# A change to a kernel

A Trainium2 kernel in raw Bass. Each change is traced through the code before it is run; then its result is given, and at the end why.

## The inputs

From the reference program:

~~~python
D_MODEL = 1024
BATCH = 1
SEQ = 1024
DEPTH = 1
MEM_LEN = 256
MIX_WIDTH = D_MODEL
GDN_HEADS = 4
GDN_HEAD_DIM = 128
GDN_WIDTH = GDN_HEADS * GDN_HEAD_DIM
CFM_WIDTH = MIX_WIDTH - GDN_WIDTH
GDN_SHORT_CONV = 4
CHUNK = 64
CFM_KERNEL = 31
XATTN_HEADS = 4
XATTN_HEAD_DIM = D_MODEL // XATTN_HEADS
D_FF = 2816
FFN_CONV = 3
EPS = 1e-6
IN_COLS = 4 * GDN_WIDTH + 2 * GDN_HEADS + 2 * CFM_WIDTH
HG_HEADS = 8
HG_DK = 128
HG_DV = D_MODEL // HG_HEADS
HG_CHUNK = 64
RET_HEADS = 8
RET_DV = D_MODEL // RET_HEADS
RET_DK = RET_DV // 2
RET_CHUNK = 128
ROPE_BASE = 10000.0
HG_Q = HG_HEADS * HG_DK
HG_V = HG_HEADS * HG_DV
RET_Q = RET_HEADS * RET_DK
RET_V = RET_HEADS * RET_DV
SPLITS = [HG_Q, HG_Q, HG_V, HG_V, RET_Q, RET_Q, RET_V, RET_V, D_MODEL, D_MODEL]
D_IN = sum(SPLITS)
_drawn_inputs = setup_inputs
def setup_inputs(seed=0):
    out = dict(first_inputs(seed))
    for name, value in second_inputs(seed + 1).items():
        if name != "x":
            out[name + "_2"] = value
    return out
def setup_inputs(seed=0):
    import zlib
    import numpy as np
    out = dict(_drawn_inputs(seed))
    spreads = {}
    factors = {'cfm_ln_b': 4.79,
     'ffn_conv_b': 4.028,
     'norm_g_2': 7.528,
     'b_ada_2': 7.663,
     'hg_lb_logits_2': 8.0,
     'hg_norm_g_2': 8.0,
     'ret_norm_g_2': 8.0}
    for name, (base, spread) in spreads.items():
        noise = np.random.default_rng([zlib.crc32(name.encode()), seed]).standard_normal(out[name].shape)
        drawn = base * np.exp(spread * noise) if base else spread * noise
        out[name] = __import__('jax').numpy.asarray(drawn.astype(out[name].dtype))
    for name, factor in factors.items():
        out[name] = (out[name] * factor).astype(out[name].dtype)
    return out
~~~

## The kernel

This version passes the check below. Parts that the changes do not touch are left out, as marked.

~~~python
from contextlib import ExitStack
import numpy as np
import concourse.bass as bass
from concourse import mybir
F32 = mybir.dt.float32
F32R = mybir.dt.float32r
I32 = mybir.dt.int32
ACT = mybir.ActivationFunctionType
ALU = mybir.AluOpType
AX_X = mybir.AxisListType.X
P = 128
D = 1024
T = 1024
NT = T // P
NK = D // P
MEM = 256
NM = MEM // P
STRIP = 2048
SC = STRIP // NK
HALF = STRIP // 2
WC = 2 * SC
EPS = 1e-6
GH, GD = 4, 128
# ... lines 24 to 29 left out
FF = 2816
FT = FF // P
FTAPS = 3
FG = FT // 2
LEVELS = 7
HH = 8
RDK = 64
N_K, N_V = D // SC, D // SC
N_CFM = 2 * CW // SC
N_GATE = GW // WC
N_QKV = 3 * GW // SC
# ... lines 41 to 47 stand in the diff
ADA_PARTS = NK // 2
N_HT = 2 * D // SC
N_HI = D // WC
# ... lines 51 to 53 left out
MEM_STRIPS = [("k", j) for j in range(N_K)] + [("v", j) for j in range(N_V)]
DURING_DELTA, _a = [], 0
for _r, _n in enumerate(ADA_JOBS[1:]):
# ... lines 57 to 69 stand in the diff
    FIRST_STRIP[_name] = len(HALVES)
    if _name in RINGS:
        _ring, _since = RINGS[_name], len(SLOT)
# ... lines 73 to 81 stand in the diff
NSTRIPS, NHALVES = len(HALVES), sum(HALVES)
SPLIT_STRIPS = [j for j in range(NSTRIPS) if PART_AT[j] is not None]
Z_HI, Z_RQ, Z_RK, Z_RV, Z_HZ, Z_GA, Z_GB, Z_RZ = 0, 1024, 1536, 2048, 3072, 4096, 5120, 6144
ZW = 7168
class Steps:
    def __init__(self, sem, names, ahead=1, base=0):
        self.sem, self.names, self.n, self.ahead = sem, names.split(), len(names.split()), ahead
        self.next, self.base = 0, base
    def start(self, eng):
        eng.sem_inc(self.sem, self.ahead * self.n)
    def at(self, name, rnd):
        return (rnd + self.ahead) * self.n + (self.names.index(name) + 1 + self.base)
    def done(self, ins, *names):
        for name in names:
            assert self.names[self.next] == name, (self.names[self.next], name)
            self.next = (self.next + 1) % self.n
        ins.then_inc(self.sem, len(names))
def after(eng, steps, name, rnd, back=0):
    eng.wait_ge(steps.sem, steps.at(name, rnd) - back * steps.n)
def prior(eng, steps, name, rnd):
    if rnd >= 0:
        after(eng, steps, name, rnd)
def build(nc, d, out):
    ctx = ExitStack()
    with ctx:
        base = (nc.sbuf_base + 63) // 64 * 64
        top = {"at": base}
        def place(name, shape, dt=F32, at=None):
            at = top if at is None else at
            size = int(np.prod(shape[1:])) * 4
            t = nc.alloc_sbuf_tensor_at(name, shape, dt, offset=at["at"])
            at["at"] += (size + 63) // 64 * 64
            return t
        def sem(name):
            return ctx.enter_context(nc.semaphore(name))
# ... lines 117 to 133 left out
        w_raw = place("w_raw", [P, STRIP])
        w_hi = [place(f"w_hi{s}", [P, HALF], F32R) for s in range(4)]
        w_lo = [place(f"w_lo{s}", [P, HALF], F32R) for s in range(4)]
        act_hi_at = top["at"]
        act_hi = place("act_hi", [P, NK, T], F32R)
        act_lo = place("act_lo", [P, NK, T], F32R)
        ab_at = top["at"]
        ab = place("ab", [P, NT, 2 * GH])
# ... lines 142 to 153 left out
        pp = [ctx.enter_context(nc.psum_tensor(f"pp{i}", [P, 1024], F32)) for i in range(4)]
        def bank(b):
            return pp[b // 2][:, (b % 2) * 512:(b % 2) * 512 + 512]
# ... lines 157 to 164 left out
        w_loaded = [sem(f"w_loaded{h}") for h in range(2)]
        w_split, w_ready, w_used = sem("w_split"), sem("w_ready"), sem("w_used")
# ... lines 167 to 177 left out
        def mixed(x, l, pair=None):
            sz, whole = 1 << l, x[:, :, :]
# ... lines 180 to 185 left out
        def weights_ready(pe, j):
            pe.wait_ge(w_ready, halves_ready(j, HALVES[j]))
        def columns(w, j, k, c, n):
            per = 2 * NK // HALVES[j] // 2
            at = k % per * (HALF // per) + c
            return w[SLOT[PART_AT[j] + k // per]][:, at:at + n]
        freed = [0, 0]
# ... lines 193 to 200 stand in the diff
            ins.then_inc(w_used, 1)
        def product_T(pe, j, mt, dst, n=T, frees=True, acts=None, cols=P):
            hn = min(n, 512)
            high, low = acts or (act_hi, act_lo)
            for k in range(NK):
                for w, both in ((w_hi, (high, low)), (w_lo, (high,))):
                    for a in both:
                        for h in range(n // hn):
# ... lines 209 to 213 left out
                            if frees:
                                begin(last)
                                frees = False
            return last
        def product_rows(pe, j, t, dst, n=WC, first=False, final=False, acts=None, ks=range(NK)):
            high, low = acts or (act_hi, act_lo)
            per = NK // HALVES[j]
            for k in ks:
                if first and k % per == 0:
                    pe.wait_ge(w_ready, halves_ready(j, k // per + 1))
# ... lines 224 to 234 left out
        BLOCK_ONE = ("front", "mixin", "gdn", "mix", "norm_mix", "xq", "xattn", "xo")
        GATE_ONLY = ("hg", "ret", "close")
        class Stage:
            barrier = True
            tables = False
            def __init__(self, name, pe="", act="", dve="", ahead=1, start=None):
# ... lines 241 to 243 left out
                self.acts = Steps(sem(name + "_act"), act, ahead) if act else None
# ... lines 245 to 248 left out
            def buf(self, name, shape, dt=F32):
                t = place(self.name + "_" + name, shape, dt, self.at)
                end = sbuf_end if self.name in BLOCK_ONE else mod_at + 2 * D * 4 if self.name in GATE_ONLY else mod_at
# ... lines 252 to 259 left out
        def sem_steps(name, names):
            return Steps(sem(name), names, 0)
        def carried_on(earlier, names, rounds):
            return Steps(earlier.sem, names, 0, earlier.base + (rounds + earlier.ahead) * earlier.n)
# ... lines 264 to 275 left out
        class ResidualNorm:
# ... lines 277 to 309 left out
            def first(self, act, t):
                F = self.F
                F.done(act.activation(self.sq[:, :], self.y[:, t, :], ACT.Square, accum_out=self.small[:, t, 0:1]), "ssy")
                after(act, F, "ssy", t)
                F.done(act.activation(self.small[:, t, 1:2], self.small[:, t, 0:1], ACT.Sqrt, bias=EPS, scale=1.0 / D), "rty")
            def second(self, act, t):
                S = self.S
                after(act, self.G, "x1", t)
                act.dma_start(x_s[t * P:(t + 1) * P, :], self.y[:, t, :]).then_inc(norm_kept[t], 16)
                if t + self.slots < NT:
                    self.load(act, t + self.slots)
                S.done(act.activation(self.sq[:, :], self.y[:, t, :], ACT.Square, accum_out=self.small[:, t, 3:4]), "ssx")
                after(act, S, "ssx", t)
                S.done(act.activation(self.small[:, t, 4:5], self.small[:, t, 3:4], ACT.Sqrt, bias=EPS, scale=1.0 / D), "rtx")
            def part(self, x, t, i):
                return x[:, 4 * i:4 * i + 4, t * P:(t + 1) * P]
# ... lines 326 to 358 left out
                N.done(dve.scalar_tensor_tensor(xn, self.y[:, t, :], self.small[:, t, 5:6], self.gx[:, :], ALU.mult, ALU.mult), "xn")
# ... lines 360 to 362 left out
            def low(self, dve, t):
                for i in range(2):
                    after(dve, self.H, f"hi{i}", t)
                    self.L.done(dve.tensor_tensor(self.part(act_lo, t, i), self.turned(t, i), self.part(act_hi, t, i).bitcast(F32), ALU.subtract), f"lo{i}")
# ... lines 367 to 373 left out
        def product_half(pe, j, mt, dst, h, frees=False):
# ... lines 375 to 382 left out
        class ProductNorm(Stage):
            barrier = False
            HT = NT // 2
# ... lines 386 to 423 left out
            def act(self, act):
                R, HT = self.norm, self.HT
# ... lines 426 to 512 left out
        def taps(dve, V, name, rnd, dst, src, w, n, bias=None, amid=None):
# ... lines 514 to 559 left out
            def slot(self, u):
                return u % self.SLOTS if u < NT else self.SLOTS + u - NT
# ... lines 562 to 615 left out
                def first(k, h):
                    j = FIRST_STRIP["cfm"] + k
                    if h == 0:
                        weights_ready(pe, j)
                    return product_half(pe, j, 0, self.mixin.dst(k)[:, h * 512:(h + 1) * 512], h, frees=(k == 0 and h == 0))
# ... lines 621 to 649 left out
                def low(u):
                    after(dve, A, f"hi{u}", 0)
                    V.done(dve.tensor_tensor(self.target(False, u), self.turned(u), self.target(True, u).bitcast(F32), ALU.subtract), f"lo{u}")
# ... lines 653 to 726 left out
                def source(c):
                    after(act, self.glus, f"glu{c}", 0)
                    if c:
                        after(act, self.longs, f"tap{c - 1}.{CTAPS - 1}", 0)
                    A.done(act.activation(pp[3][:, :], self.glu[c][:, :], ACT.Copy), f"src{c}")
# ... lines 732 to 771 left out
                def done(last):
                    last.then_inc(self.made, 1)
# ... lines 774 to 851 left out
        def recip_sqrt_refine(dve, A, V, name, rnd, m, y, tmp, extra=1.0):
# ... lines 853 to 937 left out
            def four(self, b):
                return bank(b).rearrange("p (h e) -> p h e", h=GH)
# ... lines 940 to 1596 left out
        class Attention(Stage):
            def __init__(self, queries):
# ... lines 1599 to 1605 left out
                self.exps = Steps(sem("xattn_exps"), "e0 e1 e2 e3")
                self.lows = Steps(sem("xattn_lows"), "lo")
# ... lines 1608 to 1641 left out
            def act(self, act):
# ... lines 1643 to 1645 left out
                def exps(t):
                    after(act, V, "neg", t)
                    if t >= 2:
                        after(act, PE, "pT", t - 2)
                    for h in range(XH):
                        self.exps.done(act.activation(self.p[t % 2][:, h, :], self.score_psum(t)[:, h * MEM:(h + 1) * MEM], ACT.Exp, scale=XD ** -0.5,
                                                      bias=self.st[:, t % 2, 1, h:h + 1], accum_out=self.st[:, t % 2, 2, h:h + 1]), f"e{h}")
# ... lines 1653 to 1662 left out
            def dve(self, dve):
# ... lines 1664 to 1680 left out
                for t in range(NT):
                    if t + 1 < NT:
                        softmax(t + 1)
                    after(dve, A, "hi", t)
                    self.lows.done(dve.tensor_tensor(act_lo[:, :, t * P:(t + 1) * P], pp[2][:, :].rearrange("p (m n) -> p m n", m=NK),
                                                     act_hi[:, :, t * P:(t + 1) * P].bitcast(F32), ALU.subtract), "lo")
# ... lines 1687 to 1718 stand in the diff
                self.y = place("ffn_y", [P, NT, D], F32, later)
                self.gates_at = later["at"]
                pieces = [act_hi_at + 4 * T * k + 2 * T for k in range(NK // 2)] + [act_hi_at + 4 * T * (NK + k) + 2 * T for k in range(NK // 2)]
                wide = [P, T // 2]
                self.graw = [at(f"graw{n}", wide, pieces[n]) for n in range(4)]
# ... lines 1724 to 1745 stand in the diff
                spare = {"at": spare_at}
                x = [place(f"ffn_x{s}", [P, D], F32, spare) for s in range(2)]
                sq, gy = place("ffn_sq", [P, D], F32, spare), place("ffn_gy", [P, D], F32, spare)
                assert spare["at"] <= late_end
                self.at["at"] = self.gates_at + 16 * 4 * 512
# ... lines 1751 to 1806 stand in the diff
                act.wait_ge(w_loaded[r % 2], (r // 2 + 1) * 16)
                act.wait_ge(w_used, USED_BEFORE[q])
                self.down_cast.done(act.activation(w_hi[SLOT[q]][:, :], w_raw[:, r % 2 * HALF:(r % 2 + 1) * HALF], ACT.Copy), "cast")
            def split_down(self, pool, j):
                for i in range(2):
                    r, q = RAW_AT[j] + i, PART_AT[j] + i
                    after(pool, self.down_cast, "cast", 2 * (j - FIRST_STRIP["down"]) + i)
                    pool.tensor_tensor(w_lo[SLOT[q]][:, :], w_raw[:, r % 2 * HALF:(r % 2 + 1) * HALF], w_hi[SLOT[q]][:, :].bitcast(F32), ALU.subtract).then_inc(w_ready, 1)
            def piece(self, x, n):
                return x[n % len(x)][:, :]
            def pe(self, pe):
# ... lines 1818 to 1821 left out
                for i, (r, m) in enumerate(parts):
                    weights_ready(pe, U + r)
                    product_half(pe, U + r, m, pp[2 * r + m][:, 0:512], 0, frees=(i == 0))
                    R.turn(pe, NT // 2 + i)
# ... lines 1826 to 1877 stand in the diff
                    pe.wait_ge(w_ready, halves_ready(FIRST_STRIP["down"] + n // 2, n % 2 + 1))
                    after(pe, self.gls, "lo", n)
                def down(n, u, frees=None):
# ... lines 1881 to 1883 left out
                    for a, b in ((0, 0), (0, 1), (1, 0)):
                        for h in range(2):
                            last = pe.matmul(pp[u][:, h * 512:(h + 1) * 512], g[a][:, u * P:(u + 1) * P], w[b][:, h * 512:(h + 1) * 512],
                                             start=(k == 0 and a == 0 and b == 0), stop=(k == FT - 1 and a == 1))
                            if frees is not None:
                                frees(last)
                                frees = None
                    return last
                for n in range(last_two):
                    c, k = n // FT, n % FT
                    piece_ready(n)
                    for u, t in enumerate(FCHUNKS[c]):
# ... lines 1896 to 1905 stand in the diff
                    if k < FT - 1:
                        self.down_used.done(last, "used")
                for n in range(2):
# ... lines 1909 to 1919 left out
                else:
                    after(eng, self.down_made, "made", FCHUNKS[c][-1])
            def released(self, pe):
# ... lines 1923 to 1937 stand in the diff
                def store(r):
                    after(act, V, "g", r)
                    act.dma_start(hid_s[r * P:(r + 1) * P, :], self.cb[r % 2][:, :]).then_inc(self.hid_stored[r % 2], 16)
                def load(n):
                    if n < len(FCHUNKS) * FT:
# ... lines 1943 to 1946 left out
                        act.dma_start(self.piece(self.graw, n), hid_s[k * P:(k + 1) * P, n // FT * (T // 2):(n // FT + 1) * (T // 2)]).then_inc(self.hid_loaded[n % 4], 16)
                def high(n):
                    if n < len(FCHUNKS) * FT:
                        act.wait_ge(self.hid_loaded[n % 4], self.loaded_before + 16 * (n // 4 + 1))
                        if n >= 2:
                            self.used(act, n - 2)
                        self.ghs.done(act.activation(self.piece(self.gh, n), self.piece(self.graw, n), ACT.Copy), "hi")
# ... lines 1954 to 1998 stand in the diff
                    if c and k == 0:
                        for t in FCHUNKS[c - 1]:
# ... lines 2001 to 2010 left out
                    elif n == 10:
                        for s in range(2):
                            act.wait_ge(self.hid_stored[s], self.stored_before + 16 * FT // 2)
# ... lines 2014 to 2019 left out
                def first(t):
                    after(act, self.kept, "kept", t)
                    N_.first(act, t)
# ... lines 2023 to 2034 left out
            def keep(self, act, t):
                c = [t in tiles for tiles in FCHUNKS].index(True)
# ... lines 2037 to 2061 stand in the diff
                        after(dve, V, "g", r - 1)
                    taps(dve, V, which, r, dst[:, :], sides(r, which)[:, :], lambda k: col(r, which, k), FTAPS, bias=col(r, which, FTAPS))
                def gated(r):
# ... lines 2065 to 2133 stand in the diff
                    if n and n + 1 < len(FCHUNKS) * FT:
                        low(n + 1)
                    if n == 1:
                        conv(FT - 1, "b")
                    elif n == 2:
                        gated(FT - 1)
                    if c == 1 and k == 0:
                        dve.wait_ge(mod_loaded, 16)
                    if c:
                        for what, t in {1: ((N_.scale, 0),), 3: ((N_.scale, 1),), 5: ((N_.normalise, 0), (N_.scale, 2)), 7: ((N_.normalise, 1), (N_.scale, 3)),
                                        9: ((N_.normalise, 2),), 11: ((N_.normalise, 3),)}.get(k, ()):
# ... lines 2145 to 2147 left out
        class HgInputs(Stage):
# ... lines 2149 to 2169 left out
            def exps(self, act):
                act.wait_ge(self.prep, 2)
                act.activation(self.lb[:, 2:4, :], self.lb[:, 2:4, :], ACT.Exp).then_inc(self.prep, 1)
            def first(self, dve):
                lb = self.lb
                dve.wait_ge(self.loaded, 16)
                dve.tensor_tensor(lb[:, 4, :], lb[:, 0, :], lb[:, 1, :], ALU.max).then_inc(self.prep, 1)
                dve.wait_ge(self.prep, 1)
                dve.tensor_tensor(lb[:, 2:4, :], lb[:, 0:2, :], lb[:, 4:5, :].broadcast_to((P, 2, NK)), ALU.subtract).then_inc(self.prep, 1)
            def second(self, dve):
                lb = self.lb
                dve.wait_ge(self.prep, 3)
                dve.tensor_tensor(lb[:, 5, :], lb[:, 2, :], lb[:, 3, :], ALU.add).then_inc(self.prep, 1)
                dve.wait_ge(self.prep, 4)
                dve.reciprocal(lb[:, 5, :], lb[:, 5, :]).then_inc(self.prep, 1)
                dve.wait_ge(self.prep, 5)
                dve.tensor_tensor(lb[:, 6, :], lb[:, 2, :], lb[:, 5, :], ALU.mult).then_inc(self.prep, 1)
                dve.wait_ge(self.prep, 6)
                dve.tensor_scalar(lb[:, 7, :], lb[:, 6, :], -1.0, 1.0, ALU.mult, ALU.add).then_inc(self.prep, 1)
# ... lines 2189 to 2194 left out
            def pe(self, pe):
                R = self.prev.norm
                for j in range(2 * self.JOBS):
                    h, m = j // NK % 2, j % NK
                    strip = FIRST_STRIP["hf_hq"] + j // 2
# ... lines 2200 to 2211 left out
            def act(self, act):
# ... lines 2213 to 2218 left out
                def store(j, dst, src, done):
                    h, m = j // NK % 2, j % NK
                    act.dma_start(hT_s[dst, m * P:(m + 1) * P, h * 512:(h + 1) * 512], src[j % 4][:, :]).then_inc(done[j % 4], 16)
# ... lines 2222 to 2233 left out
                def silu(j):
                    after(act, self.made, "tile", j + self.JOBS)
                    act.wait_ge(self.qst[j % 4], 16 * (j // 4))
                    self.qs.done(act.activation(self.q[j % 4][:, :], bank(2 * (j % 4)), ACT.Silu), "q")
                    after(act, self.qs, "q", j)
                    store(j, 0, self.q, self.qst)
# ... lines 2240 to 2504 left out
                def halves(x, sz):
                    return x.rearrange("p h n -> p (h n)").rearrange("p (b two n) -> p b two n", two=2, n=sz)
# ... lines 2507 to 2807 left out
        class Closing(Stage):
            HT = NT // 2
# ... lines 2810 to 2890 left out
                def store(t):
                    after(act, self.ndve, "xn", t)
                    act.dma_start(out[t * P:(t + 1) * P, :], self.y[:, t, :]).then_inc(self.stored, 16)
# ... lines 2894 to 2926 left out
            def pe(self, pe):
# ... lines 2928 to 2936 left out
                for k in range(N_GB * self.HT):
                    strip, t = k // self.HT, k % self.HT
# ... lines 2939 to 2950 left out
                for half in range(2):
                    for strip, t in self.out_units(half):
# ... lines 2953 to 2956 left out
                        if k >= 4:
                            pe.wait_ge(self.gated, k - 3)
# ... lines 2959 to 2962 left out
            def dve(self, dve):
# ... lines 2964 to 2982 left out
                def low(t):
                    after(dve, self.highs, "hi", t)
                    self.lows.done(tt(act_lo[:, :, t * P:(t + 1) * P], pp[t % 2][:, :].rearrange("p (h e) -> p h e", h=NK),
                                      act_hi[:, :, t * P:(t + 1) * P].bitcast(F32), ALU.subtract), "lo")
                def add(k, half, strip, t):
# ... lines 2988 to 2992 left out
                    tt(tmp, bank(4 + k % 4), mod[:, 2 * D + strip * WC:2 * D + (strip + 1) * WC], ALU.mult).then_inc(self.gated, 1)
                    if k % (N_OUT * self.HT) == 0:
                        dve.wait_ge(self.x_loaded[half], 16)
                    dve.wait_ge(self.gated, k + 1)
                    tt(y, y, tmp, ALU.add).then_inc(self.added, 1)
                def norm(t):
# ... lines 2999 to 3001 left out
                    self.ndve.done(dve.scalar_tensor_tensor(self.y[:, t, :], self.y[:, t, :], self.small[:, t, 2:3], self.gx[:, :], ALU.mult, ALU.mult), "xn")
# ... lines 3003 to 3026 left out
        front = Front()
        mixin = MixIn()
        delta = DeltaRule(mixin)
        front.mixin, delta.front = mixin, front
        mix = ProductNorm("mix", FIRST_STRIP["out"], d["x"], rows[2], rows[1])
        delta.fill, mix.source, mix.begun = mix, delta, NT // 2
# ... lines 3033 to 3035 left out
        ffn = Ffn(START2, xo, (front, mixin, delta))
# ... lines 3037 to 3042 left out
        block = ctx.enter_context(nc.Block())
        @block.sync
        def _(sp):
            front.load_norm(sp)
            for r in range(NHALVES):
                h = r % 2
                if r == 1:
                    sp.wait_ge(front.loaded[0], 16)
                elif r == 2:
                    sp.wait_ge(front.loaded[NT // 2 - 1], 16)
# ... lines 3053 to 3055 left out
                sp.wait_ge(w_ready, r + 1)
                sp.dma_start(w_raw[:, h * HALF:(h + 1) * HALF], d["weights"][r]).then_inc(w_loaded[h], 16)
        @block.gpsimd
        def _(pool):
            pool.sem_inc(w_ready, 2)
            copies = 0
            for j in SPLIT_STRIPS:
                if j == FIRST_STRIP["cfm"] + 1:
                    after(pool, front.vn, f"xn{NT // 2 - 1}", 0)
                elif j == FIRST_STRIP["out"]:
                    delta.move_mem(pool)
                    delta.add_tiles(pool)
                    pool.wait_ge(w_ready, halves_ready(j, 0))
                elif j == FIRST_STRIP["out"] + 2:
                    pool.wait_ge(delta.last_dve, 2)
# ... lines 3071 to 3079 stand in the diff
                for i in range(HALVES[j]):
                    r, q = RAW_AT[j] + i, PART_AT[j] + i
                    h, s = r % 2, SLOT[q]
                    raw, hi, lo = w_raw[:, h * HALF:(h + 1) * HALF], w_hi[s][:, :], w_lo[s][:, :]
                    pool.wait_ge(w_loaded[h], (r // 2 + 1) * 16)
                    if USED_BEFORE[q]:
                        pool.wait_ge(w_used, USED_BEFORE[q])
                    copies += 1
                    pool.tensor_copy(hi, raw).then_inc(w_split, 1)
                    pool.wait_ge(w_split, copies)
                    pool.tensor_tensor(lo, raw, hi.bitcast(F32), ALU.subtract).then_inc(w_ready, 1)
        @block.tensor
        def _(pe):
# ... lines 3093 to 3102 left out
        def _(act):
# ... lines 3104 to 3114 left out
        def _(dve):
# ... lines 3116 to 3123 left out
def shape_constants():
    f = np.float32
    i = np.arange(P)
    low = np.zeros((P, LEVELS, P), f)
    up = np.zeros((P, LEVELS, P), np.int32)
# ... lines 3129 to 3142 left out
        for half in range(2):
# ... lines 3144 to 3153 left out
def weight_stream(w):
# ... lines 3155 to 3172 left out
    for name, _ in DURING_DELTA:
# ... lines 3174 to 3176 left out
        for half in range(2):
            out += [*strips(w[m][0], 0, N_Q)] if m == "xa_w_q" else [*wide(w[m][0], 0, N_OUT)]
    up, down = w["ffn_w_up"][0], w["ffn_w_down"][0]
    for r in range(FT):
        out += [*strips(np.concatenate([up[:, r * P:(r + 1) * P], up[:, FF + r * P:FF + (r + 1) * P]], axis=1), 0, 1)]
    for _ in FCHUNKS:
        out += [*down.reshape(FT, P, D)]
    hq, hf, hi, hz, rq, rk, rv, rz, ga, gb = np.cumsum([0, D, D, D, D, 512, 512, D, D, D])
# ... lines 3185 to 3188 left out
    for half in range(2):
# ... lines 3190 to 3226 left out
~~~

## The check

Each version is built for the chip and then run in the instruction-level simulator with its race detector on. The run must end, and the outputs must be finite and agree with the reference within bounds. A version can fail by a data race, a semaphore race, a deadlock, NaN or inf, wrong values, a read of memory that it has not written, or a refusal by the build. The simulator fills memory that was never written with NaN and refuses most reads of bytes that still belong to an earlier tile.

## Change 1, to the kernel above

~~~diff
--- before.py
+++ after.py
@@ -41,7 +41,6 @@
 N_AB = 1
 N_OUT = D // WC
 N_Q = D // SC
-FPLAIN = 3
 FCHUNKS = ((0, 1, 2, 3), (4, 5, 6, 7))
 N_DOWN = len(FCHUNKS) * FG
 N_ADA = 3 * D // SC
@@ -57,13 +56,13 @@
     DURING_DELTA += [(f"mem{_r}", 1)] * (_r < len(MEM_STRIPS)) + [(f"ada{_j}", 1) for _j in range(_a, _a + _n)]
     _a += _n
 ORDER = [("cfm", N_CFM), ("ab", N_AB), ("qkv", N_QKV), ("gate", N_GATE), *DURING_DELTA,
-         ("out", 1), ("out_rest", 2 * N_OUT - 1), ("q", 2 * N_Q), ("o", 2 * N_OUT), ("up", FPLAIN), ("up_seven", FT - FPLAIN), ("down", N_DOWN), ("hf_hq", 2 * N_HT),
+         ("out", 1), ("out_rest", 2 * N_OUT - 1), ("q", 2 * N_Q), ("o", 2 * N_OUT), ("up", FT), ("down", N_DOWN), ("hf_hq", 2 * N_HT),
          ("z", N_HI + N_Z), ("gb_late", N_GB), ("out2", 2 * N_OUT)]
 WIDE = ("gate", "out", "out_rest", "o", "z", "gb_late", "out2")
 UNSPLIT = [name for name, _ in DURING_DELTA]
 FIRST_STRIP = {}
 RINGS = {"cfm": (0, 1, 2, 3), "out": (0, 1, 2, 3), "out_rest": (0, 1, 2, 3, 4, 5), "up": (2, 3, 0, 1), "z": (4, 5, 0, 1, 2, 3)}
-HALVES, SLOTS, RAW_AT, PART_AT = [], [], [], []
+HALVES, RAW_AT, PART_AT = [], [], []
 SLOT, USED_BEFORE = [], []
 _ring, _since, _held = RINGS["cfm"], 0, {}
 for _name, _n in ORDER:
@@ -73,9 +72,8 @@
     for _ in range(_n):
         RAW_AT.append(sum(HALVES))
         HALVES.append(4 if _name in WIDE else 2)
-        SLOTS.append(0 if _name in UNSPLIT else 4 if _name == "up_seven" else HALVES[-1])
         PART_AT.append(None if _name in UNSPLIT else len(SLOT))
-        for _ in range(SLOTS[-1]):
+        for _ in range(0 if _name in UNSPLIT else HALVES[-1]):
             SLOT.append(_ring[(len(SLOT) - _since) % len(_ring)])
             USED_BEFORE.append(_held.get(SLOT[-1], 0))
             _held[SLOT[-1]] = len(SLOT)
@@ -193,8 +191,8 @@
         def begin(ins):
             done = SPLIT_STRIPS[freed[0] - 1]
             freed[0] += 1
-            if freed[0] > 1 and SLOTS[done] > freed[1]:
-                ins.then_inc(w_used, SLOTS[done] - freed[1])
+            if freed[0] > 1 and HALVES[done] > freed[1]:
+                ins.then_inc(w_used, HALVES[done] - freed[1])
             freed[1] = 0
         def release(ins):
             freed[1] += 1
@@ -1687,32 +1685,15 @@
         class Ffn(Stage):
             barrier = False
             NORMS = NT // 2
-            X_, Z_, W_ = (4, 5), 6, 7
-            BLOCKS = "A11 S2 S1 S3 A12 A22 S4"
             def __init__(self, start, prev, before):
                 super().__init__("ffn", start=start)
                 self.prev = prev
                 def at(name, shape, where, dt=F32):
                     return place("ffn_" + name, shape, dt, {"at": where})
-                half = [P, NK // 2, T // 2]
-                size = 4 * NK // 2 * T // 2
-                end = start + 6 * size
-                names = ("T2", "T3", "T4")
-                self.T = {n: [at(f"{n}{p}", half, start + (2 * i + k) * size, F32R) for k, p in enumerate(("hi", "lo"))] for i, n in enumerate(names)}
-                self.raw = {n: at(f"{n}raw", half, start + (2 * i + 1) * size) for i, n in enumerate(names)}
-                self.r12, self.r22 = at("r12", half, end), at("r22", half, end + size)
-                self.T["T1"] = [at(f"T1{p}", half, end + (2 + k) * size, F32R) for k, p in enumerate(("hi", "lo"))]
-                self.raw["T1"] = at("T1raw", half, end + 3 * size)
-                rest = {"at": end}
-                self.ua, self.ub = place("ffn_ua", [P, T], F32, rest), place("ffn_ub", [P, T], F32, rest)
-                self.s1, self.u2, self.u3 = (place(f"ffn_{n}", [P, T // 2], F32, rest) for n in ("s1", "u2", "u3"))
-                assert rest["at"] <= end + 2 * size
-                tail = {"at": end + 4 * size}
                 spare = {"at": spare_at}
                 self.ca, self.cb = place("ffn_ca", [P, T], F32, spare), [place(f"ffn_cb{s}", [P, T], F32, spare) for s in range(2)]
-                self.S = [place(f"ffn_S{n}", [P, NK // 2 * P], F32, tail if n < 2 else spare) for n in range(4)]
                 assert spare["at"] <= late_end
-                tail["at"] += 192
+                tail = {"at": start + 4 * NT * D + 16 * 4 * 512}
                 self.w = place("ffn_w", [P, 2 * FT, FTAPS + 1], F32, tail)
                 assert tail["at"] <= sbuf_end
                 later = {"at": start}
@@ -1724,22 +1705,16 @@
                 self.gh = [at(f"gh{n}", wide, pieces[4 + n], F32R) for n in range(2)]
                 self.gl = [at(f"gl{n}", wide, pieces[6 + n], F32R) for n in range(2)]
                 front, mixin, delta = before
-                self.first = carried_on(delta.fs, "a0 b0 a1 b1 a2 b2", 4)
-                self.prods = carried_on(delta.ps, "p1 p6 p5 p7 p2 p4 p3", NT)
+                self.first = carried_on(delta.fs, "a0 b0 a1 b1", 4)
+                self.prods = carried_on(delta.ps, "a b", NT)
                 self.down_made = carried_on(front.pn, "made", 1)
                 self.down_used = carried_on(delta.is_, "used", NT)
-                self.halves = carried_on(front.an, "T1 T2 T4 T3", 1)
-                self.outs = carried_on(delta.pa, "s1 c11", NT)
                 self.silus = carried_on(delta.oa, "silu", NT)
-                self.casts = carried_on(delta.ia, self.BLOCKS, NT)
                 self.down_cast = carried_on(mixin.an, "cast", 1)
                 self.kept = carried_on(delta.fa, "kept", 4)
                 self.ghs = sem_steps("ffn_ghs", "hi")
-                self.tsum = carried_on(front.vn, "r12 T1a T1 r22 T2 T4a T4 lo2 lo1 T3 lo3 lo4", 1)
-                self.comb = carried_on(delta.iv, "u2 u3 c22 c21 c12", NT)
                 self.taps = carried_on(delta.ov, "a0 a1 a2 b0 b1 b2 g", NT)
                 self.gls = carried_on(delta.fv, "lo", 4)
-                self.wsum, self.blocks = sem_steps("ffn_wsum", "S1 S2 S3 S4"), sem_steps("ffn_blocks", self.BLOCKS)
                 self.loaded = sem("ffn_loaded")
                 self.hid_stored, self.stored_before = mixin.stored, 16 * 6
                 self.hid_loaded, self.loaded_before = front.loaded, 16 * NT // front.SLOTS
@@ -1751,56 +1726,6 @@
                 self.norm = ResidualNorm(self, self.y, x_s, None, rows[5],
                                          lambda t: ((0, 1), (2, 3), (0, 1), (4, 5), (1, 3), (5, 7), (1, 3), (5, 7))[t], (x, None, sq, gy, mod[:, D:2 * D]), shift=mod[:, 0:D])
                 assert self.at["at"] <= mod_at
-            def strip(self, i):
-                return FIRST_STRIP["up_seven"] + i
-            def slot(self, i, name):
-                n = self.BLOCKS.split().index(name)
-                return PART_AT[self.strip(i)] + n // 2, n % 2
-            def block(self, w, i, name):
-                q, part = self.slot(i, name)
-                return w[SLOT[q]][:, part * HALF // 2:(part + 1) * HALF // 2]
-            def part(self, half, m):
-                return w_raw[:, half * HALF:(half + 1) * HALF].rearrange("p (k m n) -> p k m n", k=NK // 2, m=2)[:, :, m, :]
-            def four(self, x):
-                return x.rearrange("p (k n) -> p k n", k=NK // 2)
-            def source(self, name):
-                return {"A11": self.part(0, 0), "A12": self.part(1, 0), "A22": self.part(1, 1), "S1": self.four(self.S[0][:, :]),
-                        "S2": self.four(self.S[1][:, :]), "S3": self.four(self.S[2][:, :]), "S4": self.four(self.S[3][:, :])}[name]
-            def cast(self, act, i, *names):
-                j = self.strip(i)
-                for name in names:
-                    q, _ = self.slot(i, name)
-                    if name == "A11":
-                        act.wait_ge(w_loaded[0], (RAW_AT[j] // 2 + 1) * 16)
-                    elif name in ("A12", "A22"):
-                        act.wait_ge(w_loaded[1], (RAW_AT[j] // 2 + 1) * 16)
-                    else:
-                        after(act, self.wsum, name, i)
-                    act.wait_ge(w_used, USED_BEFORE[q])
-                    self.casts.done(act.activation(self.four(self.block(w_hi, i, name)), self.source(name), ACT.Copy), name)
-            def split_seven(self, pool, j):
-                i, tt = j - FIRST_STRIP["up_seven"], pool.tensor_tensor
-                A11, A21, A12, A22 = (self.part(h, m) for h in range(2) for m in range(2))
-                S1, S2, S3, S4 = (self.four(x[:, :]) for x in self.S)
-                if i == 0:
-                    after(pool, self.prev.norm.N, "xn", NT - 1)
-                else:
-                    after(pool, self.blocks, "S4", i - 1)
-                for half in range(2):
-                    pool.wait_ge(w_loaded[half], (RAW_AT[j] // 2 + 1) * 16)
-                self.wsum.done(tt(S1, A21, A22, ALU.add), "S1")
-                after(pool, self.wsum, "S1", i)
-                self.wsum.done(tt(S2, S1, A11, ALU.subtract), "S2")
-                self.wsum.done(tt(S3, A11, A21, ALU.subtract), "S3")
-                after(pool, self.wsum, "S2", i)
-                self.wsum.done(tt(S4, A12, S2, ALU.subtract), "S4")
-                after(pool, self.wsum, "S4", i)
-                for name in self.BLOCKS.split():
-                    after(pool, self.casts, name, i)
-                    self.blocks.done(tt(self.four(self.block(w_lo, i, name)), self.source(name), self.four(self.block(w_hi, i, name)).bitcast(F32), ALU.subtract), name)
-                    if name in ("A11", "A22"):
-                        after(pool, self.blocks, name, i)
-                        pool.sem_inc(w_ready, 1)
             def cast_down(self, act, m):
                 j, i = FIRST_STRIP["down"] + m // 2, m % 2
                 r, q = RAW_AT[j] + i, PART_AT[j] + i
@@ -1826,52 +1751,11 @@
                 R.ready(pe, 1)
                 for i, (r, m) in enumerate(parts):
                     self.first.done(product_half(pe, U + r, m, pp[2 * r + m][:, 512:1024], 1, frees=(i == 2)), f"{'ab'[m]}{r}")
-                for m in range(2):
-                    after(pe, V, "ab"[m] + "2", 0)
-                    weights_ready(pe, U + 2)
-                    self.first.done(product_T(pe, U + 2, m, pp[m], frees=(m == 0)), "ab"[m] + "2")
-                high, low = 0, 512
-                def product(i, name, dst, block, acts, start, stop, frees=None):
-                    after(pe, self.blocks, block, i)
-                    hi, lo = self.block(w_hi, i, block), self.block(w_lo, i, block)
-                    for k in range(NK // 2):
-                        for w, a in ((hi, acts[0]), (hi, acts[1]), (lo, acts[0])):
-                            last = pe.matmul(bank(dst), w[:, k * P:(k + 1) * P], a[:, k, :], start=(start and k == 0 and w is hi and a is acts[0]),
-                                             stop=(stop and k == NK // 2 - 1 and w is lo), skip_group_check=True)
-                            if frees is not None:
-                                frees(last)
-                                frees = None
-                    self.prods.done(last, name)
-                def plain(k, h):
-                    return tuple(x[:, k * NK // 2:(k + 1) * NK // 2, h * T // 2:(h + 1) * T // 2] for x in (act_hi, act_lo))
-                def whole(x):
-                    return tuple(part[:, :, :] for part in x)
-                for i in range(FT - FPLAIN):
-                    X = self.X_[i % 2]
-                    if i == 0:
-                        after(pe, V, "b2", 1)
-                    prior(pe, self.outs, "c11", i - 2)
-                    product(i, "p1", X, "A11", plain(0, 0), True, True, frees=begin)
-                    prior(pe, self.comb, "c21", i - 1)
-                    if i == 0:
-                        after(pe, self.tsum, "lo2", 0)
-                    product(i, "p6", self.Z_, "S2", whole(self.T["T2"]), True, True)
-                    prior(pe, self.comb, "c12", i - 1)
-                    if i == 0:
-                        after(pe, self.tsum, "lo1", 0)
-                    product(i, "p5", self.W_, "S1", whole(self.T["T1"]), True, True, frees=release)
-                    if i == 0:
-                        after(pe, self.tsum, "lo3", 0)
-                    after(pe, self.comb, "u2", i)
-                    product(i, "p7", self.Z_, "S3", whole(self.T["T3"]), False, True)
-                    after(pe, self.outs, "s1", i)
-                    product(i, "p2", X, "A12", plain(1, 0), False, True, frees=release)
-                    if i == 0:
-                        after(pe, self.tsum, "lo4", 0)
-                    after(pe, self.comb, "u3", i)
-                    product(i, "p4", self.Z_, "A22", whole(self.T["T4"]), False, True)
-                    after(pe, self.comb, "c22", i)
-                    product(i, "p3", self.W_, "S4", plain(1, 1), False, True, frees=release)
+                for r in range(2, FT):
+                    for m in range(2):
+                        after(pe, V, "ab"[m] + "2", r - 2)
+                        weights_ready(pe, U + r)
+                        self.prods.done(product_T(pe, U + r, m, pp[2 * (r % 2) + m], frees=(m == 0)), "ab"[m])
                 N_ = self.norm
                 last_two = len(FCHUNKS) * FT - 2
                 def piece_ready(n):
@@ -1896,10 +1780,9 @@
                         if k == 0 and c:
                             after(pe, self.kept, "kept", FCHUNKS[c - 1][u])
                         elif k == 0 and u < 2:
-                            after(pe, V, "b2", 2)
+                            after(pe, V, "b2", FT - 2)
                         elif k == 0:
-                            after(pe, self.outs, "c11", FT - FPLAIN - 1)
-                            after(pe, self.comb, "c12", FT - FPLAIN - 1)
+                            after(pe, V, "b2", FT - 1)
                         last = down(n, u, (begin, release)[n % 2] if u == 0 else None)
                         if k == FT - 1:
                             self.down_made.done(last, "made")
@@ -1923,15 +1806,11 @@
                 after(pe, self.kept, "kept", NT - 1)
             def act(self, act):
                 V, R, N_ = self.taps, self.prev.norm, self.norm
-                SEVEN = FT - FPLAIN
                 for t in range(NT // 2, NT):
                     R.high(act, t)
                 act.dma_start(self.w[:, :, :], d["ffn_cols"]).then_inc(self.loaded, 16)
                 self.bounds.load(act)
                 R.settled(act)
-                def halves(name, step):
-                    after(act, self.tsum, step, 0)
-                    self.halves.done(act.activation(self.T[name][0][:, :, :], self.raw[name][:, :, :], ACT.Copy), name)
                 def silu(r):
                     after(act, V, "a2", r)
                     self.silus.done(act.activation(self.ca[:, :], self.ca[:, :], ACT.Silu), "silu")
@@ -1954,45 +1833,19 @@
                 def cast_down(m):
                     if m < len(FCHUNKS) * FT:
                         self.cast_down(act, m)
-                halves("T1", "T1")
-                halves("T2", "T2")
-                silu(0)
-                self.bounds.exps(act)
-                halves("T4", "T4")
-                store(0)
-                halves("T3", "T3")
-                self.cast(act, 0, "A11", "S2", "S1", "S3")
-                silu(1)
-                store(1)
-                for i in range(SEVEN):
-                    r, more = FPLAIN + i, i + 1 < SEVEN
-                    if i == 0:
-                        self.cast(act, 0, "A12", "A22")
-                    self.cast(act, i, "S4")
-                    after(act, self.prods, "p1", i)
-                    if i:
-                        after(act, self.comb, "c21", i - 1)
-                    self.outs.done(act.activation(self.s1[:, :], bank(self.X_[i % 2]), ACT.Copy), "s1")
-                    if more:
-                        self.cast(act, i + 1, "A11", "S2")
-                    else:
+                for r in range(FT - 1):
+                    silu(r)
+                    if r == 0:
+                        self.bounds.exps(act)
+                    store(r)
+                    if r == FT - 3:
                         for n in range(4):
                             load(n)
                         cast_down(0)
-                    silu(r - 1)
-                    if more:
-                        self.cast(act, i + 1, "S1", "S3")
-                    else:
+                    elif r == FT - 2:
+                        cast_down(1)
                         high(0)
                         high(1)
-                        cast_down(1)
-                    after(act, self.prods, "p2", i)
-                    after(act, V, "a2", r - 1)
-                    self.outs.done(act.activation(self.ua[:, 0:T // 2], bank(self.X_[i % 2]), ACT.Copy), "c11")
-                    store(r - 1)
-                    if more:
-                        self.cast(act, i + 1, "A12", "A22")
-                    else:
                         cast_down(2)
                 for n in range(len(FCHUNKS) * FT):
                     c, k = n // FT, n % FT
@@ -2037,25 +1890,19 @@
                 after(act, self.down_made, "made", t)
                 self.kept.done(act.activation(self.y[:, t, :], pp[t - FCHUNKS[c][0]][:, :], ACT.Copy), "kept")
             def dve(self, dve):
-                V, R, N_, C, S = self.taps, self.prev.norm, self.norm, self.comb, self.tsum
-                SEVEN, tt = FT - FPLAIN, dve.tensor_tensor
+                V, R, N_, tt = self.taps, self.prev.norm, self.norm, dve.tensor_tensor
                 R.settled(dve)
                 dve.wait_ge(self.loaded, 16)
                 def sides(r, which):
-                    if r < FPLAIN:
-                        return pp[2 * (r % 2) + "ab".index(which)]
-                    return {"a": self.ua, "b": self.ub}[which]
+                    return pp[2 * (r % 2) + "ab".index(which)]
                 def col(r, which, k):
                     return self.w[:, r + "ab".index(which) * FT, k:k + 1]
                 def conv(r, which):
                     dst = self.ca if which == "a" else self.cb[r % 2]
-                    if r < FPLAIN:
+                    if r < 2:
                         after(dve, self.first, f"{which}{r}", 0)
-                    elif which == "a":
-                        after(dve, C, "c12", r - FPLAIN)
-                        after(dve, self.outs, "c11", r - FPLAIN)
                     else:
-                        after(dve, C, "c21", r - FPLAIN)
+                        after(dve, self.prods, which, r - 2)
                     if which == "b" and r >= 2:
                         dve.wait_ge(self.hid_stored[r % 2], self.stored_before + 16 * (r // 2))
                     if which == "a" and r:
@@ -2065,69 +1912,19 @@
                     after(dve, self.silus, "silu", r)
                     after(dve, V, "b2", r)
                     V.done(tt(self.cb[r % 2][:, :], self.ca[:, :], self.cb[r % 2][:, :], ALU.mult), "g")
-                def combine(i, name):
-                    s1, z, w, n = self.s1[:, :], bank(self.Z_), bank(self.W_), T // 2
-                    after(dve, self.prods, {"u2": "p6", "u3": "p7", "c22": "p5", "c21": "p4", "c12": "p3"}[name], i)
-                    if name == "u2":
-                        after(dve, self.outs, "s1", i)
-                    elif name == "c22":
-                        after(dve, C, "u3", i)
-                    elif name == "c12":
-                        after(dve, C, "u2", i)
-                    a, b, dst = {"u2": (s1, z, self.u2[:, :]), "u3": (s1, z, self.u3[:, :]), "c22": (self.u3[:, :], w, self.ub[:, n:T]),
-                                 "c21": (s1, z, self.ub[:, 0:n]), "c12": (self.u2[:, :], w, self.ua[:, n:T])}[name]
-                    C.done(tt(dst, a, b, ALU.add), name)
-                def plain(x, k, h):
-                    return x[:, k * NK // 2:(k + 1) * NK // 2, h * T // 2:(h + 1) * T // 2].bitcast(F32)
-                def step(name, dst, a, b, op, *before):
-                    for x in before:
-                        after(dve, S, x, 0)
-                    S.done(tt(dst, a, b, op), name)
-                def tlow(n):
-                    after(dve, self.halves, f"T{n}", 0)
-                    hi, lo = self.T[f"T{n}"]
-                    S.done(tt(lo[:, :, :], self.raw[f"T{n}"][:, :, :], hi[:, :, :].bitcast(F32), ALU.subtract), f"lo{n}")
-                T1, T2, T3, T4 = (self.raw[f"T{n}"][:, :, :] for n in range(1, 5))
-                r12, r22 = self.r12[:, :, :], self.r22[:, :, :]
-                after(dve, R.L, "lo1", NT - 1)
-                step("r12", r12, plain(act_hi, 0, 1), plain(act_lo, 0, 1), ALU.add)
-                step("T1a", T1, r12, plain(act_hi, 0, 0), ALU.subtract, "r12")
-                step("T1", T1, T1, plain(act_lo, 0, 0), ALU.subtract, "T1a")
-                step("r22", r22, plain(act_hi, 1, 1), plain(act_lo, 1, 1), ALU.add)
-                step("T2", T2, r22, T1, ALU.subtract, "T1", "r22")
-                conv(0, "a")
-                step("T4a", T4, plain(act_hi, 1, 0), T2, ALU.subtract, "T2")
-                step("T4", T4, T4, plain(act_lo, 1, 0), ALU.add, "T4a")
-                self.bounds.first(dve)
-                conv(0, "b")
-                gated(0)
-                tlow(2)
-                tlow(1)
-                step("T3", T3, r22, r12, ALU.subtract)
-                tlow(3)
-                tlow(4)
-                conv(1, "a")
-                self.bounds.second(dve)
-                conv(1, "b")
-                gated(1)
                 def low(n):
                     after(dve, self.ghs, "hi", n)
                     self.gls.done(tt(self.piece(self.gl, n), self.piece(self.graw, n), self.piece(self.gh, n).bitcast(F32), ALU.subtract), "lo")
-                for i in range(SEVEN):
-                    r = FPLAIN + i
-                    if i:
-                        combine(i - 1, "c12")
-                    conv(r - 1, "a")
-                    combine(i, "u2")
-                    conv(r - 1, "b")
-                    combine(i, "u3")
-                    combine(i, "c22")
-                    gated(r - 1)
-                    if i == SEVEN - 1:
-                        low(0)
-                        low(1)
-                    combine(i, "c21")
-                combine(SEVEN - 1, "c12")
+                for r in range(FT - 1):
+                    conv(r, "a")
+                    conv(r, "b")
+                    gated(r)
+                    if r == 0:
+                        self.bounds.first(dve)
+                    elif r == 1:
+                        self.bounds.second(dve)
+                low(0)
+                low(1)
                 conv(FT - 1, "a")
                 for n in range(len(FCHUNKS) * FT):
                     c, k = n // FT, n % FT
@@ -3071,9 +2868,6 @@
                 elif j == FIRST_STRIP["z"]:
                     after(pool, ffn.norm.L, "lo1", NT - 1)
                     ffn.norm.settled(pool)
-                if FIRST_STRIP["up_seven"] <= j < FIRST_STRIP["down"]:
-                    ffn.split_seven(pool, j)
-                    continue
                 if FIRST_STRIP["down"] <= j < FIRST_STRIP["hf_hq"]:
                     ffn.split_down(pool, j)
                     continue
~~~

### Trace

1. The hunks, in order:
   - Constants and ring: `FPLAIN` and `SLOTS` go. "up" becomes FT = 22 strips of two halves on ring (2,3,0,1), and "up_seven" goes.
   - `begin` counts `HALVES` instead of `SLOTS` on `w_used`.
   - `Ffn.__init__`: the T/S/r12/u buffers go. `ffn_w` moves to `start + 4*NT*D + 16*4*512`. `first` becomes "a0 b0 a1 b1", `prods` becomes "a b", and five carried Steps plus two new-semaphore Steps go.
   - The seven-product helpers (`cast`, `split_seven` and others) go.
   - PE: rounds 2..21 use `product_T` into `pp[2 * (r % 2) + m]`. The waits before `down` change to `b2`.
   - ACT: one loop of `silu`/`store` over 21 rounds, with `load`, `cast_down` and `high` placed at rounds 19 and 20.
   - DVE: one loop of `conv`/`gated`, and `sides` always reads `pp`.
   - Pool: the `split_seven` branch goes.

2. Do the weight slots still count correctly? "up" now takes 44 slots from (2,3,0,1): strip 0 holds 2,3; strip 1 holds 0,1; strip 2 holds 2,3 again; strip 21 holds 0,1. "down" carries on at ring index 44 mod 4 = 0, slot 2. `frees=(i == 0)` on strip 0, `frees=(i == 2)` on strip 1 and `frees=(m == 0)` on each later strip call `begin` once per strip, those after strip 0 each adding 2 for the strip before. Strip r+1 needs strip r-1 freed, which the `begin` on strip r does. The down pieces alternate `begin` and `release`, one part each, so the total matches `USED_BEFORE`.

3. Does the raw ring keep its order? The generic Pool path copies `hi`, waits on `w_split`, subtracts `lo` and increments `w_ready` once per half. The sync queue waits `w_ready >= r + 1` from a start of 2, so half r loads only after half r-2 is split. "up" had two raw halves per strip before as well, and `RAW_AT` is unchanged. This closes.

4. Are the Steps sequences legal? `first.done` runs in the second-half loop with names from `{'ab'[m]}{r}`; four names match four parts, whose printed order depends on a left-out line that is unchanged. `prods.done` goes a, b for each r, so r = 2 is round 0, r = 21 is round 19, and `conv` waits `after(dve, self.prods, which, r - 2)`. `taps` runs a0 a1 a2 b0 b1 b2 g per round, matching conv a, conv b, gated. The last round is split over n = 0..2 of the down loop in that same order.

5. PSUM: r = 2 writes pp[0] and pp[1] after `a2`, `b2` of round 0; r = 3 writes pp[2], pp[3] after round 1; r = 21 writes pp[2], pp[3] after round 19. Down's first chunk puts u = 0, 1 in pp[0], pp[1] after `b2` of round FT-2 = 20, the last reader of those. u = 2, 3 wait `b2` of round 21. DVE reaches conv(21,"b") at n == 1, after work on low(0) and low(1), and PE's n = 0 piece needs only `gls` lo 0. No cycle appears in these waits.

6. `cb[r % 2]`: conv b of round 2 waits for `stored_before + 16`, which store(0) supplies; round 20 waits for 160, ten stores of even rows 0..18. ACT issues store(18) before silu(19). `ca` is rewritten only after g of r-1. Both close.

7. Where do the gated pieces lie? `pieces = [act_hi_at + 4 * T * k + 2 * T for k in range(NK // 2)] + ...`: `act_hi` is [P, 8, 1024] float32r, 4096 bytes per k. Piece k starts 2048 bytes in and is 512 columns wide. So graw0..3 are `act_hi[:, k, 512:1024]`, k = 0..3. gh0, gh1 are `act_lo[:, 0..1, 512:1024]`, and gl0, gl1 are `act_lo[:, 2..3, 512:1024]`. Is that quarter dead when `load` starts?

8. In the old form the seven products used `plain(0, 0)`, `plain(1, 0)` and `plain(1, 1)`; quarter (0, 1) was read only by the early sums and the plain rounds. In the new form `product_T(pe, U + r, m, ...)` has n = T and default acts, so it loops all k and both column halves of `act_hi` and `act_lo` through r = 21. Quarter (0, 1) now lives until prods round 19 ends.

9. ACT by hand: at r = 19 it runs silu(19), then store(19), which waits `after(act, V, "g", r)` with r = 19, then load(0..3). g of 19 implies `b2` of 19, hence `prods` "b" round 17 (strip 19). PE's strip 21 starts its a side only once `a2` of 19 is done and its b side once `b2` of 19 is done. So when ACT issues the loads, nothing shows strip 20 complete, and strip 21 is starting or running. The DMA writes `act_hi[:, 0:4, 512:1024]`, the bytes those matmuls stream.

10. Might the left-out lines of `load` hold the wait? They are unchanged from a version where `prods` had names p1..p7 and where this quarter needed no guard from the up products. A wait on `prods` for a strip-20 or strip-21 product needs the new names "a"/"b", which unchanged lines could not name. The V waits could not help either: taps round 21, the only proof that strip 21 finished, is issued by DVE after low(0), which needs high(0), which needs load(0). A wait on it there would be circular.

11. The same happens at r = 20: `high(0)` and `high(1)` follow g of 20, which proves strip 20 but not strip 21. They write gh over `act_lo[:, 0..1, 512:]`, and DVE's low(0), low(1) write `act_lo[:, 2..3, 512:]` before conv(21,"a") waits on `prods`. PE may still be reading all of these for strip 21. The Trainium skill says engines run in parallel and synchronise only through semaphores, and none links these pairs.

12. `ffn_w` now starts at start + 65536, the same address that `self.at` is given before the norm's buffers. What those left-out buffers are cannot be totalled here, so this stays a secondary doubt.

13. Ranking: the overwrite of `act_hi`'s second column half by the loads, unordered with strips 20 and 21, follows from printed lines on every schedule, and the race detector would flag it before any wrong value is compared. Counts, slots and banks close. Forecast: a data race.

Verdict before the run: it fails with a data race (chance of passing: 4 in 100).

### Result

The version failed with a data race.

~~~text
RaceCondition: Single-core race (core 0)
WRITE(ffn_graw0_202) without proper synchronization with prior op READ(act_hi_70) which is PE instruction #5725, but this WRITE is only synchronized with PE instructions through #5719. The current op is SDMA packets on HWDGE queue of Activation (qActDynamicHW) engines 0,1,2,3,4,5,6,7,8,9,10,11,12,13,14,15 (#132 on engine 0).
Prior Instruction I-8670 :  PE Matmult out=[dt.float32@pp0_set+512:[[1024, 128], [1, 512]]] in=[dt.float32r@act_hi_70_set+512:[[8192, 128], [1, 512]], dt.float32r@w_lo2_68_set:[[1024, 128], [1, 128]]] start_tensor_calc=False stop_tensor_calc=False tile_size=(128, 128) tile_position=(0, 0) 
Current Instruction I-16540 : ACT DMACopy wait:S[mixin_stored0]>=112 out=[dt.float32@ffn_graw0_202_set:[[512, 128], [1, 512]]] in=[dt.float32@hid_s_set:[[1024, 128], [1, 512]]] queue=qActDynamicHW mode=Copy oob_is_err=True cce_op=AluOpType.bypass single_packet=False ant_dge_precooked=True  update:S[front_loaded0]+=16
~~~

## Why change 1 failed

Another version passed the same check. Against the failing version:

~~~diff
--- before.py
+++ after.py
@@ -1699,7 +1699,7 @@
                 later = {"at": start}
                 self.y = place("ffn_y", [P, NT, D], F32, later)
                 self.gates_at = later["at"]
-                pieces = [act_hi_at + 4 * T * k + 2 * T for k in range(NK // 2)] + [act_hi_at + 4 * T * (NK + k) + 2 * T for k in range(NK // 2)]
+                pieces = [self.gates_at + 2 * T * k for k in range(8)]
                 wide = [P, T // 2]
                 self.graw = [at(f"graw{n}", wide, pieces[n]) for n in range(4)]
                 self.gh = [at(f"gh{n}", wide, pieces[4 + n], F32R) for n in range(2)]
@@ -1926,13 +1926,12 @@
                 low(0)
                 low(1)
                 conv(FT - 1, "a")
+                conv(FT - 1, "b")
                 for n in range(len(FCHUNKS) * FT):
                     c, k = n // FT, n % FT
                     if n and n + 1 < len(FCHUNKS) * FT:
                         low(n + 1)
-                    if n == 1:
-                        conv(FT - 1, "b")
-                    elif n == 2:
+                    if n == 2:
                         gated(FT - 1)
                     if c == 1 and k == 0:
                         dve.wait_ge(mod_loaded, 16)
~~~

The message names the pair. The Activation queue's DMA writes `ffn_graw0`, whose wait is `S[mixin_stored0]>=112`, and is not ordered after a PE matmul's read of `act_hi` from column 512.

`pieces[0]` is `act_hi_at + 2 * T`, that is `act_hi[:, 0, 512:1024]`. The change makes rounds 2 to 21 run `product_T(pe, U + r, m, ...)` with n = T and the default acts, so these bytes are read up to strip 21. ACT issues `load(0)` at r = 19 behind `after(act, V, "g", r)`. That proves `b2` of round 19 and so only strip 19's products. The 112 is `stored_before` 96 plus 16, the store of row 0, and orders nothing of strip 20 on PE.

The ids fit strip 20, side a, which uses slot 2 and pp[0]. Its sixth matmul is k = 0, `w_lo`, `high`, h = 1, and #5725 is six after #5719. Naming that strip is an inference from the loop order.

In the passing kernel the seven products read, of `act_hi` and `act_lo`, only `plain(0, 0)`, `plain(1, 0)` and `plain(1, 1)`, so this quarter was dead by then.

The repair's `pieces = [self.gates_at + 2 * T * k for k in range(8)]` gives all pieces separate bytes, which cures the race. A chip is exposed too (not run): the Trainium skill's architecture overview says engines synchronise only through semaphores and calls unsynced access to the same memory a real hazard.

The trace in hindsight. The forecast was right, by the real cause: steps 7 to 9. Step 9's "strip 21 is starting or running" does not follow, though: the waits only permit it, and PE may still be in strip 20, as the ids suggest.

Step 5 is false: "after work on low(0) and low(1)" omits `low(2)`, which runs at n == 1 before `conv(FT - 1, "b")`. It waits for `high(2)`, hence `self.used(act, n - 2)`, likely piece 0 (body left out). Piece 0's u = 2, 3 wait for `b2` of round 21. So "No cycle appears" is likely wrong too. The passing version hoists that conv (failing version's deadlock not run).

Step 4's "split over n = 0..2": conv a precedes the loop.

Step 6's "waits for 160" leaves out `stored_before`: the wait of round 20 is for 96 + 160 = 256.

Step 2's "one part each": the first down `begin` adds 2.

Step 10's "the only proof" holds among the `taps` steps alone: `prods` "b" round 19 proves it too.

Step 10 also argued about left-out `load` lines; the message's "only synchronized with PE instructions through #5719" settles that doubt.

To carry over. When a change replaces products that read only part of an operand with ones that read all of it, recheck every buffer placed over the formerly dead part against the last new reader. When a wait moves to a later step, follow that step's whole queue, including the calls issued just before it, back to the waiter.
